# A change to a kernel

A Trainium2 kernel in raw Bass. Each change is traced through the code before it is run; then its result is given, and at the end why.

## The inputs

From the reference program:

~~~python
D_MODEL = 1024
BATCH = 1
SEQ = 512
DEPTH = 2
N_MIXERS = 2
HEAD_DIM = 64
N_HEADS = D_MODEL // HEAD_DIM
ATTN_WIDTH = N_HEADS * HEAD_DIM
ROPE_THETA = 10000.0
NORM_EPS = 1e-6
NSA_KV_HEADS = 2
NSA_GROUP = N_HEADS // NSA_KV_HEADS
NSA_KV_WIDTH = NSA_KV_HEADS * HEAD_DIM
NSA_BRANCHES = 3
CMP_LEN = 32
CMP_STRIDE = 16
CMP_HIDDEN = 256
SLC_LEN = 64
SLC_TOP = 16
WIN_LEN = 512
NSA_IN = ATTN_WIDTH + 6 * NSA_KV_WIDTH + ATTN_WIDTH + NSA_BRANCHES * N_HEADS
SLC_Q_BLOCK = 32
WIN_Q_BLOCK = 128
DIL_PATTERNS = ((128, 1), (512, 4), (2048, 16))
DIL_GROUP_HEADS = (N_HEADS - 2 * (N_HEADS // 3), N_HEADS // 3, N_HEADS // 3)
DIL_IN = 4 * ATTN_WIDTH
DIL_Q_BLOCK = 32
DEPTH_2 = 1
N_Q_HEADS = 8
N_KV_HEADS = 2
Q_PER_KV = N_Q_HEADS // N_KV_HEADS
ATTN_WIDTH_2 = N_Q_HEADS * HEAD_DIM
KV_WIDTH = N_KV_HEADS * HEAD_DIM
WINDOW = 128
ATTN_BLOCK = WINDOW
CONV_WIDTH = D_MODEL - ATTN_WIDTH_2
CONV_K = 3
IN_PROJ_WIDTH = ATTN_WIDTH_2 + 2 * KV_WIDTH + 3 * CONV_WIDTH
def setup_inputs(seed=0):
    out = dict(first_inputs(seed))
    for name, value in second_inputs(seed + 1).items():
        if name != "x":
            out[name + "_2"] = value
    return out
def setup_inputs(seed=0):
    import zlib
    import numpy as np
    out = dict(_drawn_inputs(seed))
    spreads = {}
    factors = {'norm_g': 5.637,
     'ada_b': 4.553,
     'nsa_pe_k': 8.0,
     'nsa_pe_v': 8.0,
     'nsa_ck_w1': 4.466,
     'nsa_ck_w2': 4.407,
     'norm1_g_2': 7.341,
     'q_norm_g_2': 8.0,
     'k_norm_g_2': 8.0,
     'sinks_2': 8.0,
     'attn_out_g_2': 8.0,
     'conv_out_g_2': 8.0,
     'norm2_g_2': 8.0,
     'peer_wq_2': 3.939,
     'peer_subkeys_2': 3.993,
     'peer_u_2': 4.387,
     'peer_v_2': 3.937}
    for name, (base, spread) in spreads.items():
        noise = np.random.default_rng([zlib.crc32(name.encode()), seed]).standard_normal(out[name].shape)
        drawn = base * np.exp(spread * noise) if base else spread * noise
        out[name] = jnp.asarray(drawn.astype(out[name].dtype))
    for name, factor in factors.items():
        out[name] = (out[name] * factor).astype(out[name].dtype)
    return out
~~~

## The kernel

This version passes the check below. Parts that the changes do not touch are left out, as marked.

~~~python
import math
from contextlib import ExitStack
import numpy as np
import concourse.bass as bass
from concourse import mybir
F32 = mybir.dt.float32
F32R = mybir.dt.float32r
U32 = mybir.dt.uint32
I32 = mybir.dt.int32
ALU = mybir.AluOpType
ACT = mybir.ActivationFunctionType
AX = mybir.AxisListType
P = 128
T = 512
D = 1024
TT = T // P
KD = D // P
DH = 64
# ... lines 19 to 27 left out
PH, PK, PTOP = 8, 128, 16
DIL_GROUPS = ((0, 6), (6, 11), (11, 16))
# ... lines 30 to 35 stand in the diff
             band129=2 * P, band128=2 * P, mcmp=TT * CMP_PAD, iota=P, iota16=PTOP,
             valid=TT)
CONST_FIRST = 2 * P
SMALL = dict(c=KD, c2=KD, ng0=KD, ng1=KD, fg=KD, n1g=KD, n2g=KD, adab=96, qg=1, kg=1,
             aog=4, cog=4, convw=12, sinks=NQ2, pek=16, pev=16, w2k=2 * DH, w2v=2 * DH, invf=1)
def offsets(widths):
    at, out = 0, {}
# ... lines 43 to 49 left out
def stream():
# ... lines 51 to 53 left out
    load("ada", FIRST_PIECES)
# ... lines 55 to 60 left out
    for _ in range(4):
# ... lines 62 to 66 left out
    def with_modulation(pieces, units):
        for u, name in enumerate(pieces):
# ... lines 69 to 83 left out
def build(nc, w_stream, consts_in, small_dram, x_in, pos_in, perm_in, u_in, v_in, u_rows, out, gates_dram, gelu_dram):
    ctx = ExitStack()
    with ctx:
        def sb(name, shape, dt=F32):
            return ctx.enter_context(nc.sbuf_tensor(name, shape, dt))
        def sem(name):
            return ctx.enter_context(nc.semaphore(name))
        ps = ctx.enter_context(nc.psum_tensor("ps", [P, 8, 512], F32))
# ... lines 92 to 95 left out
        mod = sb("mod", [P, 96])
        amp = sb("amp", [P, 4, KD])
        csil = sb("csil", [P, 2, KD])
# ... lines 99 to 106 left out
        def place(name, at, shape, dt=F32):
# ... lines 108 to 117 left out
        def S(name):
            a, b = SMALL_AT[name]
            return sml[:, a:b]
# ... lines 121 to 130 left out
        const_in, const_rest = sem("const_in"), sem("const_rest")
        x_loaded = sem("x_loaded")
        piece_in = [sem(f"piece_in{i}") for i in range(R)]
# ... lines 134 to 141 left out
        class Work:
            asked = FIRST_PIECES
# ... lines 144 to 147 left out
        for n, name in enumerate(STREAM):
# ... lines 149 to 152 left out
        raw_used = {}
        hi_done, lo_done = sem("hi_done"), sem("lo_done")
# ... lines 155 to 161 stand in the diff
        def used_of(n):
            return n - sum(a < n for a in ada_list)
        def ask_pieces(sp, upto):
            while Work.asked < min(upto, N_PIECES):
                n = Work.asked
                m = n - R
                if m >= FIRST_PIECES:
                    if m in split_of:
                        sp.wait_ge(lo_done, split_of[m] + 1)
                    elif m in ada_place:
                        sp.wait_ge(ada_used, ada_place[m] + 1)
                    else:
                        sp.wait_ge(piece_used, used_of(m + 1))
                sp.dma_start(ring[:, n % R, :], w_stream[n]).then_inc(piece_in[n % R], 16)
                Work.asked += 1
        def split_hi(act, n):
# ... lines 178 to 180 left out
            act.wait_ge(piece_in[n % R], 16 * (n // R + 1 - FIRST_PIECES // R))
            if i >= RS:
                act.wait_ge(piece_used, used_of(split_list[i - RS] + 1))
            act.activation(w_split[:, i % RS, 0, :], ring[:, n % R, :], ACT.Copy).then_inc(hi_done, 1)
        def split_lo(pool, n):
# ... lines 186 to 189 left out
            pool.tensor_tensor(w_split[:, i % RS, 1, :], ring[:, n % R, :],
                               w_split[:, i % RS, 0, :].bitcast(F32), ALU.subtract).then_inc(lo_done, 1)
        def piece_ready(pe, n):
# ... lines 193 to 199 left out
            pe.wait_ge(piece_in[n % R], 16 * (n // R + 1 - FIRST_PIECES // R))
# ... lines 201 to 211 left out
        def feature_group(pe, pieces, banks, src, src_ready, order=range(KD), between=None):
            w = {}
            half = KD // 2
# ... lines 215 to 220 left out
            for at in range(half):
# ... lines 222 to 228 left out
            for j in range(len(banks)):
                for at in range(half, KD):
# ... lines 231 to 246 left out
                    mm.then_inc(piece_used, 1)
        def ada_piece(dve, j, sums):
# ... lines 249 to 256 stand in the diff
                block = ring[:, piece % R, :]
# ... lines 258 to 264 stand in the diff
                dve.scalar_tensor_tensor(out=total, in0=block, scalar=c, in1=total,
                                         op0=ALU.mult, op1=ALU.add).then_inc(ada_used, 1)
        def ada_chunk(pe, chunk, sums, bank):
            pe.wait_ge(ada_used, (chunk + 1) * KD)
            for b in range(KD):
                col = chunk * KD + b
                mm = pe.matmul(ps[:, bank, col:col + 1], sums[:, chunk % sums.shape[1], b * P:(b + 1) * P],
                               C("ones")[:, 0:1], start=True, stop=True)
            mm.then_inc(ada_taken, 1)
        def ada_take(dve, chunk, bank):
            dve.wait_ge(ada_taken, chunk + 1)
            cols = slice(chunk * KD, (chunk + 1) * KD)
            dve.tensor_tensor(mod[:, cols], ps[:, bank, cols], S("adab")[:, cols], ALU.add)
        h_parts = (h_hi, h_lo)
        def tile_tokens(i):
            return slice(i * P, (i + 1) * P)
# ... lines 281 to 287 left out
            def wait(self, eng, n):
                eng.wait_ge(self.sem, self.base + n)
        shared = {}
        def since(name, n):
            s, base = shared.get(name) or (sem(name), 0)
            shared[name] = (s, base + n)
            return Since(s, base)
        def norm_parts(tag, src, dst, sq, units, bank, amps, shifts, parts=None):
            half = units // 2
# ... lines 297 to 300 left out
            def dve_squares(dve):
                for k in range(0, units, 2):
                    dve.tensor_tensor(sq[:, k, :], src[:, k, :], src[:, k, :], ALU.mult).then_inc(sq_d.sem, 1)
            def act_squares(act):
                for k in range(1, units, 2):
                    act.activation(sq[:, k, :], src[:, k, :], ACT.Square).then_inc(sq_a.sem, 1)
# ... lines 307 to 367 left out
        class ColumnNorm:
# ... lines 369 to 383 left out
            def root_table(self, act):
                act.activation(sdev[:, 0:1], C("ones")[:, 0:1], ACT.Sqrt)
            def act_square(self, act, u, added_x):
                added_x.wait(act, u + 1)
                if 3 <= u:
                    self.totaled.wait(act, (u - 2) * self.sets)
                for s in range(self.sets):
                    dst = self.total[:, s, :] if u == 0 else self.sq[:, u % 2, s, :]
# ... lines 392 to 395 left out
                    ins.then_inc(self.squared.sem, 1)
            def dve_total(self, dve, u):
# ... lines 398 to 401 left out
                for s in range(self.sets):
                    self.squared.wait(dve, u * self.sets + s + 1)
                    dve.tensor_tensor(self.total[:, s, :], self.total[:, s, :], self.sq[:, u % 2, s, :],
                                      ALU.add).then_inc(self.totaled.sem, 1)
            def pe_sums(self, pe):
                self.totaled.wait(pe, (KD - 2) * self.sets)
                for s in range(self.sets):
                    for i in range(TT):
                        pe.matmul(ps[:, 7, s * TT + i:s * TT + i + 1], self.total[:, s, tile_tokens(i)],
                                  C("ones")[:, 0:1], start=True, stop=True)
                for s in range(self.sets):
                    self.squared.wait(pe, (KD - 1) * self.sets + s + 1)
                    for i in range(TT):
                        at = (2 + s) * TT + i
                        mm = pe.matmul(ps[:, 7, at:at + 1], self.sq[:, (KD - 1) % 2, s, tile_tokens(i)],
                                       C("ones")[:, 0:1], start=True, stop=True)
                mm.then_inc(self.summed.sem, 1)
# ... lines 419 to 437 stand in the diff
                    self.varied.wait(act, s + 1)
                    act.activation(sdev[:, s * TT:(s + 1) * TT], var[:, s * TT:(s + 1) * TT],
                                   ACT.Sqrt).then_inc(self.rooted.sem, 1)
            def dve_chain(self, dve, between=None):
# ... lines 442 to 458 left out
                if self.sets == 2:
                    first = ps[:, 7, 5 * TT:6 * TT]
                    n = note("dve", dve.tensor_copy(first, cols(rstd, 0)))
                    dve.wait_ge(dve_step, n)
                    for _ in range(2):
                        n = note("dve", dve.tensor_tensor(cols(var, 1), cols(var, 1), first, ALU.mult))
# ... lines 465 to 468 left out
                    n = note("dve", dve.tensor_tensor(cols(rstd, 1), cols(rstd, 1), first, ALU.mult))
                    dve.wait_ge(dve_step, n)
                dve.sem_inc(self.inverted.sem, 1)
            def pe_spread(self, pe):
                self.inverted.wait(pe, 1)
                for s in reversed(range(self.sets)):
                    for i in range(TT):
                        mm = pe.matmul(ps[:, self.banks[s], tile_tokens(i)],
# ... lines 477 to 496 left out
            def act_upper(self, act):
                for k in range(KD):
                    self.scaled.wait(act, k + 1)
# ... lines 500 to 506 stand in the diff
        mod0_done = sem("mod0_done")
        TWO_PI = (6.28125, 0.0019350051879882812, 3.019916050561733e-07)
        ada_sum0 = area(14336, 2, PIECE)
        units2 = [*PIECES["cmp_in"], *PIECES["ksw"], *PIECES["q"], *PIECES["vsw"], *PIECES["z"]]
        with phase() as block:
# ... lines 512 to 525 stand in the diff
            def _(act):
                act.wait_ge(small_in, 16)
                for i, name in enumerate(("c", "c2")):
# ... lines 529 to 547 stand in the diff
            def _(dve):
                dve.wait_ge(small_in, 16)
                dve.wait_ge(silu_done, 2)
                def pieces(js):
                    for j in js:
                        ada_piece(dve, j, ada_sum0)
# ... lines 554 to 562 stand in the diff
            rotated, cosed = since("rope_rotated", n), since("rope_cosed", n)
            sined, roped = since("rope_sined", n), since("rope_roped", n)
# ... lines 565 to 583 left out
        def rope_direct(n, raw, t1, dst, bank, raw_ready):
            cosed, sined, roped = since("rope_cosed", n), since("rope_sined", 4 * n), since("rope_roped", n)
# ... lines 586 to 605 left out
            def wait(eng, i):
                sems[order[i]].wait(eng, sum(o == order[i] for o in order[:i + 1]))
# ... lines 608 to 624 left out
        ev2 = {who: since("evacuated_" + who, order2.count(who)) for who in ("dve", "act")}
# ... lines 626 to 640 left out
        def piece_of(u):
            return units2[u]
# ... lines 643 to 649 stand in the diff
            act.activation(k_stack[rows_of(half), 0, g], qr[rows_of(g), 0:2, :], ACT.Copy).then_inc(stack_hi, 1)
        def key_lower(pool, g, half):
            pool.tensor_tensor(k_stack[rows_of(half), 1, g], qr[rows_of(g), 0:2, :],
                               k_stack[rows_of(g), 0, g].bitcast(F32), ALU.subtract).then_inc(stack_lo, 1)
        with phase() as block:
            @block.sync
            def _(sp):
                ask_pieces(sp, PIECES["z"][-1] + 1 + R)
            @block.tensor
            def _(pe):
# ... lines 660 to 664 left out
                feature_group(pe, units2[0:2], (0, 1), h_parts, n0.done)
# ... lines 666 to 746 left out
            def _(act):
                def unit(u):
# ... lines 749 to 812 left out
            def _(pool):
# ... lines 814 to 816 left out
                n0.done.wait(pool, KD)
# ... lines 818 to 831 left out
                pool.tensor_tensor(q_first[rows_of(1)], qr[rows_of(0), 2:10, tile_tokens(FIRST)],
                                   q_first[rows_of(0)].bitcast(F32), ALU.subtract).then_inc(stack_lo, 1)
# ... lines 834 to 839 left out
            def _(dve):
# ... lines 841 to 881 left out
                def cmp_finish(i):
# ... lines 883 to 897 left out
                    for half in range(2):
                        us = slice(4 * half, 4 * half + 4)
                        ins = dve.tensor_tensor(dst[:, us, :, :],
                                                ps[:, 6 + half, :].rearrange("p (u g d) -> p u g d", g=2, d=DH),
                                                crv[:, us, :].unsqueeze(3).to_broadcast([P, 4, 2, DH]), ALU.mult)
                        if half == 0:
# ... lines 904 to 906 left out
                def modulation(first):
                    for j in (first, first + 1):
# ... lines 909 to 920 left out
                cmp_finish(3)
                ada_take(dve, 2, 0)
# ... lines 923 to 929 stand in the diff
            N = len(units)
            neg = area(work, SB, T) if sink_neg is None else sink_neg
            prt = area(work + SB * T, TB, T)
            prob = place("prob_" + tag, prob_at, [PB, T])
            pad_zero, pad_dve, pad_act = since("pad_zero", 2 * len(pads)), since("pad_dve", len(pads)), since("pad_act", len(pads))
            nmax = area(work + 3584, N)
            den = area(work + 3584 + N, N)
            s_done, neg_done, exp_done = since("att_scores", N), since("att_neg", N), since("att_exp", N)
            t_done, pv_done = since("att_transposed", N), since("att_pv", N)
            copied = [since("att_copied_act", N - N // CY), since("att_copied_dve", N // CY)]
            o_read = since("att_o_read", N // 8)
# ... lines 941 to 967 left out
            def _(pe):
                if pe_first:
                    pe_first(pe)
                for n in range(N + LP):
                    if n < N:
# ... lines 973 to 980 left out
                        if pe_ready:
                            pe_ready(pe, n)
                        for j, part in enumerate(k):
# ... lines 984 to 997 left out
                    if n >= LP:
                        m = n - LP
                        wait_copied(pe, m)
                        if m % 8 == 0 and m >= 16:
                            o_read.wait(pe, m // 8 - 1)
                        vb = units[m][3]
                        for b, v in enumerate(vb):
                            mm = pe.matmul(ps[:, 5 + (m // 8) % 2, (m % 8) * DH:(m % 8 + 1) * DH],
# ... lines 1006 to 1011 stand in the diff
                    act.activation(dst[DH:P, 1], src[DH:P], ACT.Copy).then_inc(pad_act.sem, 1)
                if act_first:
                    act_first(act)
                for n in range(N + LT):
# ... lines 1016 to 1024 left out
                    if act_filler and n < N:
                        act_filler(act, n, o_read)
            @block.vector
            def _(dve):
# ... lines 1029 to 1032 left out
                for n in range(N + LP + 1):
# ... lines 1034 to 1046 left out
                    if n > LP and (n - LP - 1) % 8 == 7:
# ... lines 1048 to 1050 left out
                        finish(dve, g, ps[:, 5 + g % 2, :].rearrange("p (h d) -> p h d", d=DH),
                               den[:, 8 * g:8 * g + 8], nmax[:, 8 * g:8 * g + 8], o_read)
            @block.gpsimd
            def _(pool):
# ... lines 1055 to 1057 left out
                if finish_pool:
                    finish_pool(pool, o_read)
                if pool_filler:
                    pool_filler(pool)
# ... lines 1062 to 1075 stand in the diff
                nsa_units.append((queries(half, i)[:, h, :], [k_stack[:, part, half, branch, 0:(i + 1) * P] for part in range(2)],
                                  C("causal")[:, T - (i + 1) * P:T],
                                  [(vs, vw)[branch][:, b, half * DH:(half + 1) * DH] for b in range(i + 1)], BIG))
        def turn_upper(act, t):
            half, i = turns[t]
            act.activation(queries(half, i)[rows_of(half)], qr[rows_of(half), 2:10, tile_tokens(i)],
                           ACT.Copy).then_inc(turn_hi, 1)
        def turn_lower(pool, t):
            half, i = turns[t]
            pool.wait_ge(turn_hi, t + 1)
            if t:
                pool.wait_ge(turn_lo, t)
# ... lines 1088 to 1100 stand in the diff
            if n % 8 == 0 and branch == 0 and (half, i) in turns:
                pe.wait_ge(turn_lo, turns.index((half, i)) + 1)
# ... lines 1103 to 1105 left out
        def nsa_finish(dve, g, o, den, nmax, o_read):
            half, branch, i = groups[g]
# ... lines 1108 to 1110 left out
            v = note("dve", dve.tensor_tensor(r, r, gate[:, i, 24 * half + 1 + branch:24 * half + 24:3], ALU.mult))
# ... lines 1112 to 1114 left out
            dve.tensor_tensor(gtmp[:, g % 2, :].rearrange("p (h d) -> p h d", d=DH), o,
                              r.unsqueeze(2).to_broadcast([P, 8, DH]), ALU.mult).then_inc(o_read.sem, 1)
        def nsa_finish_pool(pool, o_read):
# ... lines 1118 to 1120 left out
            for g, (half, branch, i) in enumerate(groups):
                o_read.wait(pool, g + 1)
                if g:
# ... lines 1124 to 1152 stand in the diff
            @block.sync
            def _(sp):
                ask_pieces(sp, at + KD + R)
            @block.tensor
            def _(pe):
# ... lines 1158 to 1160 left out
                for u in range(3, KD):
                    added_x.wait(pe, u - 2)
# ... lines 1163 to 1165 left out
            def _(dve):
                dve_before(dve)
                for u in range(KD):
                    dve.wait_ge(piece_used, used_of(at + u + 1))
                    dve.scalar_tensor_tensor(out=xT[:, u, :], in0=ps[:, 4 + u % 3, :],
                                             scalar=gate_cols[:, u:u + 1], in1=xT[:, u, :],
                                             op0=ALU.mult, op1=ALU.add).then_inc(added_x.sem, 1)
                    norm.dve_total(dve, u)
            @block.scalar
            def _(act):
# ... lines 1176 to 1178 left out
                norm.root_table(act)
                for u in range(KD):
                    if u + 3 < KD:
                        split_hi(act, at + u + 3)
                    norm.act_square(act, u, added_x)
# ... lines 1184 to 1200 left out
        with phase() as block:
            def dve5(dve):
# ... lines 1203 to 1211 left out
                dve.tensor_tensor(mod[:, 24:64], ps[:, 7, 24:64], S("adab")[:, 24:64], ALU.add).then_inc(e_mod, 1)
# ... lines 1213 to 1242 left out
        pos_i, ang, turns = area(19456, T).bitcast(I32), area(19968, T), area(16384, 2, T)
# ... lines 1244 to 1249 left out
        with phase() as block:
            @block.sync
            def _(sp):
                sp.dma_start(orders, perm_in).then_inc(orders_in, 16)
                sp.dma_start(pos_i, pos_in.partition_broadcast(P)).then_inc(pos_loaded, 16)
# ... lines 1255 to 1365 left out
        def plain_finish(dst):
            def finish(dve, g, o, den, nmax, o_read):
# ... lines 1368 to 1370 left out
                dve.tensor_tensor(dst(g), o, r.unsqueeze(2).to_broadcast([P, 8, DH]), ALU.mult).then_inc(o_read.sem, 1)
            return finish
        with phase() as block:
            dnmax, dden = attention("dil", block, dil_units, 20480, plain_finish(
# ... lines 1375 to 1377 left out
                act_filler=lambda act, n, o_read: split_hi(act, out_f + (n - 48) // 8) if n in (48, 56) else None,
# ... lines 1379 to 1402 left out
        with phase() as block:
# ... lines 1404 to 1416 left out
            def dve8(dve):
# ... lines 1418 to 1444 left out
                dve.sem_inc(f_y, 1)
# ... lines 1446 to 1478 left out
            def pe8(pe):
# ... lines 1480 to 1483 left out
                for u in range(KD):
                    if u >= 4:
                        pe.wait_ge(f_z, u - 3)
                    groups = [(0 if u < 3 else 1 if u < 5 else 2, 0, P)]
                    if u == 5:
                        groups = [(1, 0, DH), (2, DH, P)]
# ... lines 1490 to 1528 left out
        with phase() as block:
# ... lines 1530 to 1616 left out
            def _(dve):
# ... lines 1618 to 1673 left out
                dve.wait_ge(ada_taken, 11)
                dve.tensor_tensor(mod[:, 72:88], ps[:, 5, 72:88], S("adab")[:, 72:88], ALU.add).then_inc(mod_taken, 1)
# ... lines 1676 to 1689 left out
        def win_finish(dve, g, o, den, nmax, o_read):
# ... lines 1691 to 1693 left out
            dve.tensor_tensor(o10[:, g, :].rearrange("p (h d) -> p h d", d=DH), o,
                              r.unsqueeze(2).to_broadcast([P, 8, DH]), ALU.mult).then_inc(o_read.sem, 1)
# ... lines 1696 to 1715 left out
        def win_dve_first(dve):
# ... lines 1717 to 1724 left out
            dve.sem_inc(g_inv, 1)
# ... lines 1726 to 1744 left out
        def win_act_filler(act, n, o_read):
# ... lines 1746 to 1751 left out
            if n % 8 == 7 and n >= 15:
                o_read.wait(act, n // 8)
# ... lines 1754 to 1760 left out
        with phase() as block:
            def act11(act):
# ... lines 1763 to 1765 left out
                for u in range(4):
                    act.wait_ge(g_t, u + 1)
                    act.activation(h_hi[:, u, :], ps[:, u, :], ACT.Identity,
                                   scale=S("aog")[:, u:u + 1]).then_inc(g_hi, 1)
            def dve11(dve):
# ... lines 1771 to 1776 left out
                for u in range(4):
                    dve.wait_ge(g_hi, 4 + u + 1)
                    dve.scalar_tensor_tensor(out=h_lo[:, u, :], in0=ps[:, u, :], scalar=S("aog")[:, u:u + 1],
                                             in1=h_hi[:, u, :].bitcast(F32), op0=ALU.mult,
                                             op1=ALU.subtract).then_inc(g_lo, 1)
            def pe11(pe):
                pe.wait_ge(g_diag, 4)
                for u in range(4):
                    for i in range(TT):
                        mm = pe.matmul(ps[:, u, tile_tokens(i)], o10[:, i, u * P:(u + 1) * P], diag11[:, i, :],
                                       start=True, stop=True)
                    mm.then_inc(g_t, 1)
            n3 = ColumnNorm(10240, amp[:, 3, :], mod[:, 72:80], (6,))
            out_projection("g", block, out_g, Since(g_lo, 0), mod[:, 64:72], dve11, None, act11, n3,
# ... lines 1791 to 1794 left out
        ev12 = {who: since("evacuated_" + who, order12.count(who)) for who in ("dve", "act")}
        left12 = evacuated(order12, ev12)
        k_sum = sem("k_sum")
        units12, sub12 = PIECES["wq"], PIECES["subkeys"][0]
# ... lines 1799 to 1805 stand in the diff
            def _(sp):
                ask_pieces(sp, N_PIECES)
                sp.wait_ge(piece_used, used_of(units12[15] + 1))
                for m in range(RAWS):
                    sp.dma_start(t_raw[:, m, :], u_in[m]).then_inc(t_landed[m], 16)
            @block.tensor
            def _(pe):
                n3.pe_spread(pe)
                feature_group(pe, units12[0:3], (0, 1, 2), h_parts, n3.done)
                for u in range(3, 16):
                    if u >= 4:
# ... lines 1817 to 1824 stand in the diff
                        left12(pe, 15)
                        left12(pe, 14)
                    if (u - 16) % 8 == 0:
                        w = piece_ready(pe, sub12 + s)
                    for j in range(4):
                        mm = pe.matmul(ps[:, u % 4, j * P:(j + 1) * P], qp[:, s * 8 + q * 4 + j, tile_tokens(i)],
# ... lines 1831 to 1861 left out
            def _(dve):
                n3.dve_chain(dve)
                n3.dve_scale(dve)
                for u in range(1, 32, 2):
# ... lines 1866 to 1872 stand in the diff
        t_split = place("t_split", WR_AT + RAWS * PIECE, [RAWS, 2, PIECE], F32R)
        e_gel = place("e_gel", WR_AT + 3 * RAWS * PIECE, [2, NT])
# ... lines 1875 to 1917 left out
        NVB = PK // VB
        gelb = area(0, 2, VB * NT)
# ... lines 1920 to 1926 stand in the diff
        y_evac = {"act": sem("y_evac_act"), "dve": sem("y_evac_dve")}
        half_done = sem("half_done")
# ... lines 1929 to 1945 left out
        with phase() as block:
            @block.sync
            def _(sp):
                def load(m):
                    if m >= RAWS:
                        lowered(sp, m - RAWS)
                    sp.dma_start(t_raw[:, m % RAWS, :], table_tile(m)).then_inc(t_landed[m % RAWS], 16)
                def weights_load(b):
                    s = b % 2
                    for i in range(2):
                        sp.wait_ge(e_stored[i], 16 * (VB // 2) * (b + 1))
                    if b >= 2:
                        sp.wait_ge(w_lo, b - 1)
                    sp.dma_start(gelb[:, s, :].rearrange("p (e t) -> p e t", t=NT), gelu_dram[b]).then_inc(gel_in[s], 16)
                    sp.dma_start(gateb[:, s, :].rearrange("p (c n) -> p c n", c=NCH),
                                 gates_dram[:, :, b * VB * CHUNK:(b + 1) * VB * CHUNK].rearrange("c p n -> p c n")
                                 ).then_inc(gate_in[s], 16)
                for m in range(RAWS, PK + RAWS):
                    load(m)
                    if m == PK:
                        for i in range(2):
                            sp.wait_ge(stored[i], 16 * (NCH // 2))
# ... lines 1968 to 1974 left out
                for i in range(KD // 2):
                    sp.wait_ge(x_final, 2 * i + 2)
                    sp.dma_start(out[:, 2 * i:2 * i + 2, :], xT[:, 2 * i:2 * i + 2, :]).then_inc(out_stored, 16)
                sp.wait_ge(out_stored, 16 * (KD // 2))
            @block.tensor
            def _(pe):
# ... lines 1981 to 2005 left out
                def down(n):
# ... lines 2007 to 2013 left out
                    for half in range(2):
                        if half == 1 and n == PK - 1:
                            mm.then_inc(half_done, 1)
                        for i in range(TT - 1):
                            at = n % VB * NT + i * P
                            for v, w in HI_LO:
                                mm = pe.matmul(ps[:, 2 * i + half, :], w_split[:, b % 2, w, at:at + P],
# ... lines 2021 to 2026 stand in the diff
                mm.then_inc(h_turned, 1)
                for n in range(PK):
# ... lines 2029 to 2044 left out
                    mm.then_inc(y_turned, 1)
# ... lines 2046 to 2052 stand in the diff
                def gelu(n):
                    act.wait_ge(t_done, n + 1)
# ... lines 2055 to 2063 left out
                def selection(i):
                    act.wait_ge(t_tr, i)
                    act.activation(selT[:, :, tile_tokens(i)], ps[:, i % 2, 0:3 * P].rearrange("p (a b) -> p a b", b=P),
# ... lines 2067 to 2079 left out
                for m in range(RAWS):
                    upper(m)
                for n in range(PK):
                    gelu(n)
                    upper(n + RAWS)
# ... lines 2085 to 2114 left out
            def _(pool):
                def lower(m):
                    pool.wait_ge(t_hi, m + 1)
                    pool.tensor_tensor(t_split[:, m % RAWS, 1, :], t_raw[:, m % RAWS, :],
                                       t_split[:, m % RAWS, 0, :].bitcast(F32), ALU.subtract).then_inc(t_lo, 1)
# ... lines 2120 to 2159 left out
            def _(dve):
# ... lines 2161 to 2258 left out
                                          selT[:, 2, t + s:t + s + 1], ALU.is_equal, ALU.mult).then_inc(hot, 1)
                    paced(1.64)
# ... lines 2261 to 2267 stand in the diff
                def weight_lower(b):
                    s = b % 2
# ... lines 2270 to 2272 left out
                def table_lower(m):
                    dve.wait_ge(t_hi, m + 1)
                    dve.tensor_tensor(t_split[:, m % RAWS, 1, :], t_raw[:, m % RAWS, :],
                                      t_split[:, m % RAWS, 0, :].bitcast(F32), ALU.subtract).then_inc(t_lo_dve, 1)
# ... lines 2277 to 2284 left out
                        dve.scalar_tensor_tensor(out=acc, in0=vrows[j % NBV], scalar=w_tok[:, j:j + 1], in1=acc,
                                                 op0=ALU.mult, op1=ALU.add).then_inc(v_added, 1)
# ... lines 2287 to 2292 stand in the diff
                    hots(q)
                while Pace.dots < SLOTS:
# ... lines 2295 to 2320 left out
                for k in range(KD):
                    dve.wait_ge(y_turned, k + 1)
                    dve.scalar_tensor_tensor(out=xT[:, k, :], in0=ps[:, (6, 0, 2, 4)[k % 4], :],
                                             scalar=mod[:, 88 + k:89 + k], in1=xT[:, k, :],
# ... lines 2325 to 2333 left out
        at = k % chunks * cols
# ... lines 2335 to 2465 left out
~~~

## The check

Each version is built for the chip and then run in the instruction-level simulator with its race detector on. The run must end, and the outputs must be finite and agree with the reference within bounds. A version can fail by a data race, a semaphore race, a deadlock, NaN or inf, wrong values, a read of memory that it has not written, or a refusal by the build. The simulator fills memory that was never written with NaN and refuses most reads of bytes that still belong to an earlier tile. The race detector takes semaphore waits and drains, with what follows from them, as order. Queue order serves between TensorE's matmuls and transposes, except in the row-tile case below; on another engine it does not order a compute instruction's write after an earlier compute instruction's read, whatever the distance. It also counts as data races, when nothing orders them, two engines on one PSUM bank and 32-partition quadrant, reads included; two matmuls from different row tiles of one tiling mode into one bank and quadrant; and two Pool instructions in which different Q7 cores both read or both write the same 16 partitions, the cores being counted from each operand's start partition. A wait on an engine's compute instruction covers its earlier compute instructions. Most reads of SBUF or PSUM bytes last written under another tensor's name are refused, padding included.

## Change 1, to the kernel above

~~~diff
--- before.py
+++ after.py
@@ -30,6 +30,8 @@
 R = 4
 RS = 3
 FIRST_PIECES = 16
+FIRST_GROUPS = (1, 1, 2, 3, 3, 3, 2, 1)
+BY_PE = 8
 PIECE = KD * P
 CHUNK = 48
 CONST = dict(ident=P, ones=P, rot=P, bones=P, cos=T, sin=T, causal=T, causal16=P,
@@ -155,7 +157,8 @@
         ada_list = PIECES["ada"]
         ada_place = {n: i for i, n in enumerate(ada_list)}
         ada_used = sem("ada_used")
-        first_in = [sem(f"first_in{i}") for i in range(FIRST_PIECES // 2)]
+        first_in = [sem(f"first_in{i}") for i in range(len(FIRST_GROUPS))]
+        first_of = [i for i, n in enumerate(FIRST_GROUPS) for _ in range(n)]
         first_at = [place(f"first{j}", at, [PIECE])[:, :] for j, at in enumerate(
             [HR_AT + i * PIECE for i in range(8)] + [8192 + i * PIECE for i in range(6)] + [16384, 17408])]
         ada_taken = sem("ada_taken")
@@ -249,8 +252,11 @@
             piece, chunk, k = ada_list[j], j // KD, j % KD
             which = int(chunk >= 6)
             c = csil[:, which, k:k + 1]
+            if j == BY_PE:
+                dve.sem_inc(ada_used, 1)
+                return
             if j < FIRST_PIECES:
-                dve.wait_ge(first_in[j // 2], 32)
+                dve.wait_ge(first_in[first_of[j]], 16 * FIRST_GROUPS[first_of[j]])
                 block = first_at[j]
             else:
                 dve.wait_ge(piece_in[piece % R], 16 * (piece // R + 1 - FIRST_PIECES // R))
@@ -258,7 +264,7 @@
             total = sums[:, chunk % sums.shape[1], :]
             if k == 0 and chunk >= 2:
                 dve.wait_ge(ada_taken, chunk - 1)
-            if k == 0:
+            if k == 0 or j == BY_PE + 1:
                 dve.tensor_scalar(total, block, c, None, ALU.mult).then_inc(ada_used, 1)
             else:
                 dve.wait_ge(ada_used, j)
@@ -419,19 +425,13 @@
             def act_squares_stored(self, act):
                 for k in range(KD):
                     act.activation(self.sq[:, k, :], xT[:, k, :], ACT.Square).then_inc(self.squared.sem, 1)
-            def pool_total_stored(self, pool):
-                for k in range(1, KD - 1):
-                    self.squared.wait(pool, k + 1)
-                    if k >= 2:
-                        sq_added.wait(pool, k - 1)
-                    pool.tensor_tensor(self.sq[:, 0, :], self.sq[:, 0, :], self.sq[:, k, :], ALU.add).then_inc(sq_added.sem, 1)
             def pe_sums_stored(self, pe):
-                sq_added.wait(pe, KD - 2)
                 self.squared.wait(pe, KD)
                 for i in range(TT):
-                    for k, at in ((0, i), (KD - 1, 2 * TT + i)):
+                    for k in range(KD):
+                        at = i if k < KD - 1 else 2 * TT + i
                         mm = pe.matmul(ps[:, 7, at:at + 1], self.sq[:, k, tile_tokens(i)], C("ones")[:, 0:1],
-                                       start=True, stop=True)
+                                       start=(k == 0 or k == KD - 1), stop=(k >= KD - 2))
                 mm.then_inc(self.summed.sem, 1)
             def act_root(self, act):
                 for s in range(self.sets):
@@ -500,7 +500,6 @@
                     act.activation(h_hi[:, k, :], ntmp[:, k, :], ACT.Identity,
                                    bias=self.shifts[:, k:k + 1]).then_inc(self.upper.sem, 1)
         nsq, ntmp = area(0, KD, T), area(KD * T, KD, T)
-        sq_added = since("added_x", KD - 2)
         n0 = ColumnNorm(0, amp[:, 0, :], mod[:, 0:8], (5,), stored=True)
         small_in = sem("small_in")
         silu_done = sem("silu_done")
@@ -512,14 +511,11 @@
             @block.sync
             def _(sp):
                 sp.dma_start(sml[:, :], small_dram).then_inc(small_in, 16)
-                def first(js):
-                    for j in js:
-                        sp.dma_start(first_at[j], w_stream[ada_list[j]]).then_inc(first_in[j // 2], 16)
-                first(range(4))
                 for k in range(0, KD, 4):
                     sp.dma_start(xT[:, k:k + 4, :], x_in[:, k:k + 4, :]).then_inc(x_loaded, 16)
                 sp.dma_start(cst[:, 0:CONST_FIRST], consts_in[:, 0:CONST_FIRST]).then_inc(const_in, 16)
-                first(range(4, FIRST_PIECES))
+                for j in range(FIRST_PIECES):
+                    sp.dma_start(first_at[j], w_stream[ada_list[j]]).then_inc(first_in[first_of[j]], 16)
                 ask_pieces(sp, FIRST_PIECES + R)
                 sp.dma_start(cst[:, CONST_FIRST:CONST_W], consts_in[:, CONST_FIRST:CONST_W]).then_inc(const_rest, 16)
             @block.scalar
@@ -529,19 +525,26 @@
                     act.activation(csil[:, i, :], S(name), ACT.Silu).then_inc(silu_done, 1)
                 act.wait_ge(x_loaded, 32)
                 n0.act_squares_stored(act)
+                act.wait_ge(const_in, 16)
+                n0.root_table(act)
                 n0.act_root(act)
                 split_hi(act, units2[0])
                 split_hi(act, units2[1])
             @block.gpsimd
             def _(pool):
-                n0.pool_total_stored(pool)
+                pool.wait_ge(ada_used, 2 * KD)
                 split_lo(pool, units2[0])
                 split_lo(pool, units2[1])
             @block.tensor
             def _(pe):
                 pe.wait_ge(const_in, 16)
                 n0.pe_sums_stored(pe)
-                ada_chunk(pe, 0, ada_sum0, 6)
+                pe.wait_ge(first_in[first_of[BY_PE]], 16 * FIRST_GROUPS[first_of[BY_PE]])
+                pe.wait_ge(silu_done, 1)
+                for b in range(KD):
+                    pe.matmul(ps[:, 4, 32 + b:33 + b], first_at[BY_PE][:, b * P:(b + 1) * P],
+                              csil[:, 0, BY_PE - KD:BY_PE - KD + 1], start=True, stop=True)
+                ada_chunk(pe, 0, ada_sum0, 4)
                 n0.pe_spread(pe)
                 ada_chunk(pe, 1, ada_sum0, 6)
             @block.vector
@@ -554,9 +557,13 @@
                 pieces(range(11))
                 n0.dve_chain(dve, lambda: pieces(range(11, 13)))
                 pieces(range(13, FIRST_PIECES))
+                dve.wait_ge(ada_taken, 1)
+                dve.tensor_tensor(mod[:, 0:8], ps[:, 4, 0:8], S("adab")[:, 0:8], ALU.add).then_inc(mod0_done, 1)
+                dve.tensor_tensor(mod[:, 8:16], ps[:, 4, 32:40], S("adab")[:, 8:16], ALU.add).then_inc(mod0_done, 1)
+                dve.wait_ge(mod0_done, 2)
                 dve.wait_ge(ada_taken, 2)
-                dve.tensor_tensor(mod[:, 0:16], ps[:, 6, 0:16], S("adab")[:, 0:16], ALU.add).then_inc(mod0_done, 1)
-                dve.wait_ge(mod0_done, 1)
+                dve.tensor_tensor(mod[:, 8:16], ps[:, 6, 8:16], mod[:, 8:16], ALU.add).then_inc(mod0_done, 1)
+                dve.wait_ge(mod0_done, 3)
                 dve.scalar_tensor_tensor(out=amp[:, 0, :], in0=mod[:, 8:16], scalar=1.0, in1=S("ng0"),
                                          op0=ALU.add, op1=ALU.mult).then_inc(mod0_done, 1)
         def rope_parts(tag, n, raw, t1, t2, dst, cos, sin, bank0, raw_ready):
@@ -643,7 +650,7 @@
         k_stack = place("k_stack", 0, [2, 2, 2, T], F32R)
         q_first = place("q_first", 4096, [8, P], F32R)
         stack_hi, stack_lo, turn_hi, turn_lo = sem("stack_hi"), sem("stack_lo"), sem("turn_hi"), sem("turn_lo")
-        FIRST, NEXT, ORDER_LAST = 2, (0, 3, 1), (2, 0, 1, 3)
+        FIRST, NEXT = 3, (2, 1, 0)
         def rows_of(g):
             return slice(g * DH, (g + 1) * DH)
         def key_upper(act, g, half):
@@ -923,7 +930,7 @@
         def attention(tag, block, units, work, finish, finish_pool=None, pe_filler=None, dve_filler=None, ask=0,
                       pads=(), pad_units=1, prob_at=WR_AT,
                       act_filler=None, pool_filler=None, pe_first=None, act_first=None, dve_first=None, sink_neg=None,
-                      pe_ready=None):
+                      pe_ready=None, pe_last=None):
             LT, LP = 3, 5
             CY = 4
             SB, PB, TB = 3, 4, 3
@@ -1006,6 +1013,8 @@
                                            prt[:, m % TB, b * P:(b + 1) * P], v,
                                            start=(b == 0), stop=(b == len(vb) - 1))
                         mm.then_inc(pv_done.sem, 1)
+                if pe_last:
+                    pe_last(pe)
             @block.scalar
             def _(act):
                 for dst, src in pads:
@@ -1062,14 +1071,13 @@
             return nmax, den
         q_lower = place("q_lower", HR_AT + 8 * T, [8, T], F32R)
         q_second = place("q_second", HR_AT + 2 * T, [8, P], F32R)
-        groups = [(half, branch, i) for half in range(2) for branch in range(2)
-                  for i in (ORDER_LAST if half and branch else (FIRST,) + NEXT)]
-        turns = [(0, i) for i in NEXT] + [(1, i) for i in (FIRST,) + NEXT]
+        groups = [(half, branch, i) for half in range(2) for i in ((FIRST,) + NEXT if half == 0 else range(TT))
+                  for branch in range(2)]
+        turns = [(0, i) for i in NEXT] + [(1, i) for i in range(TT)]
         def queries(half, i):
             if half == 0:
                 return q_first if i == FIRST else q_lower[:, :, tile_tokens(i)]
-            at = ((FIRST,) + NEXT).index(i)
-            return (q_second, q_first, q_lower[:, :, tile_tokens(NEXT[0])], q_lower[:, :, tile_tokens(NEXT[1])])[at]
+            return (q_second, q_first, q_lower[:, :, tile_tokens(NEXT[0])], q_lower[:, :, tile_tokens(NEXT[1])])[i]
         nsa_units = []
         for half, branch, i in groups:
             for h in range(8):
@@ -1088,13 +1096,11 @@
             q = queries(half, i)
             pool.tensor_tensor(q[rows_of(1 - half)], qr[rows_of(half), 2:10, tile_tokens(i)],
                                q[rows_of(half)].bitcast(F32), ALU.subtract).then_inc(turn_lo, 1)
-        TURN_AT = {1: 1, 4: 2, 18: 3, 48: 4, 56: 5, 64: 6}
-        def nsa_act_first(act):
-            turn_upper(act, 0)
+        TURN_AT = {1: 0, 3: 1, 6: 2, 18: 3, 28: 4, 44: 5, 60: 6}
         def nsa_act_filler(act, n, o_read):
             if n in TURN_AT:
-                if n >= 48:
-                    o_read.wait(act, n // 8 - 1)
+                if n >= 28:
+                    o_read.wait(act, 2 * (TURN_AT[n] - 3))
                 turn_upper(act, TURN_AT[n])
         def nsa_pe_ready(pe, n):
             half, branch, i = groups[n // 8]
@@ -1124,29 +1130,34 @@
                     pool.wait_ge(added, g)
                 dst = ot[:, i, half * 512:(half + 1) * 512]
                 pool.tensor_tensor(dst, dst, gtmp[:, g % 2, :], ALU.add).then_inc(added, 1)
-                if g in (1, 4, 5, 6):
-                    t = 3 if g == 1 else g
+                if g in (1, 2, 4, 6):
+                    t = {1: 3, 2: 4, 4: 5, 6: 6}[g]
                     pool.wait_ge(added, g + 1)
                     turn_lower(pool, t)
                     pool.wait_ge(turn_lo, t + 1)
         ada_sum = place("ada_sum", HR_AT + 4 * T, [2, PIECE])
         NSA_ADA = 5 * KD
-        ada_pace, ada_after, due = [40 * b / 310 for b in range(5)], [], 1e-6
-        for unit in nsa_units:
-            due += ada_pace[len(unit[3])]
+        ada_pace, ada_after, due = (0, 0, 0.36, 0.5, 0.6), [], 0.0
+        blocks = [len(unit[3]) for unit in nsa_units]
+        for n, b in enumerate(blocks):
+            if n >= 3 and min(blocks[n:n + 4]) >= 2:
+                due += ada_pace[b]
             ada_after.append(min(int(due), NSA_ADA))
         assert ada_after[-1] == NSA_ADA
         def ada_dve(dve, n):
             for j in range(ada_after[n - 1] if n else 0, ada_after[n]):
                 ada_piece(dve, 3 * KD + j, ada_sum)
+        def ada_pe_last(pe):
+            for chunk in range(3, 5):
+                ada_chunk(pe, 3 + chunk, ada_sum, 7)
         def ada_pe(pe, n):
-            for chunk in range(5):
+            for chunk in range(3):
                 last = (chunk + 1) * KD - 1
                 if n == min(next(i for i, a in enumerate(ada_after) if a > last) + 2, len(nsa_units) - 1):
                     ada_chunk(pe, 3 + chunk, ada_sum, 7)
         with phase() as block:
             attention("nsa", block, nsa_units, WORK, nsa_finish, nsa_finish_pool, ada_pe, ada_dve,
-                      ada_list[8 * KD - 1] + 1 + R, act_first=nsa_act_first, act_filler=nsa_act_filler, pe_ready=nsa_pe_ready)
+                      ada_list[8 * KD - 1] + 1 + R, act_filler=nsa_act_filler, pe_ready=nsa_pe_ready, pe_last=ada_pe_last)
         def out_projection(tag, block, at, ready, gate_cols, dve_before, pe_before, act_before, norm,
                            pool_before=None, split_before=0, order=range(KD), between=None):
             added_x = since("added_x", KD)
@@ -1799,7 +1810,7 @@
         ada_sum12 = area(16384, 1, PIECE)
         RAWS = 3
         t_raw = place("t_raw", WR_AT, [RAWS, PIECE])
-        t_landed = first_in[0:RAWS]
+        t_landed = [first_in[i] for i in (0, 1, 7)]
         scv = scs.rearrange("p (s q) k -> p s (q k)", q=4)
         with phase() as block:
             @block.sync
@@ -1817,8 +1828,6 @@
                         left12(pe, u - 4)
                     feature_unit(pe, units12[u], u % 4, h_parts)
                 for u in range(16, 32):
-                    if u == 16:
-                        ada_chunk(pe, 11, ada_sum12, 5)
                     left12(pe, u - 4)
                     s, i, q = (u - 16) // 8, (u - 16) // 2 % 4, u % 2
                     if u == 16:
@@ -1866,7 +1875,6 @@
                     for j in {5: range(0, 4), 7: range(4, 8)}.get(u, ()):
                         ada_piece(dve, 11 * KD + j, ada_sum12)
                     out12(dve, "dve", u)
-                ada_take(dve, 11, 5)
         NT = T - P
         NB, NBV = 3, 6
         SLOTS = PH * PTOP
@@ -1920,7 +1928,7 @@
         gateb = area(2 * VB * NT, 2, VB * NT)
         vrows = [area(8192 + i * PIECE, PIECE) for i in range(NBV)]
         w_split = place("w_split2", 14336, [2, 2, VB * NT], F32R)
-        gel_in, gate_in = first_in[3:5], first_in[5:7]
+        gel_in, gate_in = [first_in[i] for i in (2, 6)], first_in[3:5]
         vrow_in = [Since(row_in[i], 16 * row_at.count(i)) for i in range(NBV)]
         weighed, w_hi, w_lo, v_added = sem("weighed"), sem("w_hi"), sem("w_lo"), sem("v_added")
         y_tok = area(0, TT, D)
@@ -2021,6 +2029,7 @@
                                                t_split[:, m % RAWS, v, half * 512:(half + 1) * 512],
                                                start=(n + v + w == 0), stop=(n == PK - 1 and v == 1))
                     mm.then_inc(t_done, 1)
+                ada_chunk(pe, 11, ada_sum12, 2)
                 pe.wait_ge(h_ready, 1)
                 for k in range(KD):
                     mm = pe.transpose(ps[:, 4 + k // 4, k % 4 * P:(k % 4 + 1) * P], h_sum[:, k, :], ident)
@@ -2046,7 +2055,7 @@
             @block.scalar
             def _(act):
                 def upper(m):
-                    act.wait_ge(t_landed[m % RAWS], 16 * (m // RAWS + 3))
+                    act.wait_ge(t_landed[m % RAWS], 16 * (m // RAWS + 2))
                     if m >= RAWS:
                         act.wait_ge(t_done, m - RAWS + 1)
                     act.activation(t_split[:, m % RAWS, 0, :], t_raw[:, m % RAWS, :], ACT.Copy).then_inc(t_hi, 1)
@@ -2261,7 +2270,7 @@
                 def weigh(b):
                     s = b % 2
                     dve.wait_ge(gel_in[s], 16 * (b // 2 + 3))
-                    dve.wait_ge(gate_in[s], 16 * (b // 2 + 3))
+                    dve.wait_ge(gate_in[s], 16 * (b // 2 + 4))
                     gel = gelb[:, s, :].rearrange("p (e c t) -> p e c t", e=VB, t=CHUNK)
                     dve.tensor_tensor(gel, gel, gateb[:, s, :].rearrange("p (c e t) -> p e c t", e=VB, t=CHUNK),
                                       ALU.mult).then_inc(weighed, 1)
@@ -2287,6 +2296,7 @@
                 step(dve.tensor_copy(ps[:, 3, 0:P], C("iota")))
                 dve.tensor_tensor(h_sum, h_hi[:, :, 0:P].bitcast(F32), h_lo[:, :, 0:P].bitcast(F32),
                                   ALU.add).then_inc(h_ready, 1)
+                ada_take(dve, 11, 2)
                 for i in range(TT):
                     topk(i)
                 for q in range(QUADS):
~~~

### Trace

1. The diff, hunk by hunk.
- Constants: `FIRST_GROUPS`, `BY_PE = 8`. `first_in` keeps 8 semaphores, now one per group.
- `ada_piece`: j = 8 becomes a bare `dve.sem_inc(ada_used, 1)`, and j = 9 starts the chunk 1 sum.
- Stored norm: the Pool totals go, and TensorE accumulates the squares in bank 7. `sq_added` is removed.
- First phase: load order, `root_table` on ACT, a Pool wait, PE product for piece 8 in bank 4, new `mod` adds.
- NSA: `FIRST`/`NEXT`, `groups`, `turns`, `queries`, `TURN_AT`, Pool turns, ada pacing, `pe_last`.
- Last phases: `t_landed`, `gel_in`, `gate_in` and their wait values. Chunk 11 moves to the expert phase, bank 2.

2. Group counts. 1+1+2+3+3+3+2+1 = 16. The map is j 0→0, 1→1, 2–3→2, 4–6→3, 7–9→4, 10–12→5, 13–14→6, 15→7. Every wait asks for the whole group (48 for j = 7..9), so no partial count of DMAs in flight is trusted.

3. Reuse of these semaphores. `t_landed` takes groups 0, 1, 7, base 16, and `16 * (m // RAWS + 2)` is 32 for m = 0. `gel_in` takes 2 and 6, base 32, first wait 48. `gate_in` takes 3 and 4, base 48, first wait 64. All agree.

4. PE product. Output [128,1] = piece 8 transposed times `csil[:, 0, 0]`; chunk 1, k = 0 needs exactly that column. `silu_done >= 1` covers the first Silu, and `first_in[4] >= 48` covers the piece. Columns 32..39 of bank 4 are disjoint from 0..7. A start flag clears bits and not data, and each column is complete, so nothing is lost. DVE reads bank 4 after `ada_taken >= 1`, and chunk 1 goes to bank 6. No printed PE write to bank 4 follows in this phase.

5. Squares. Per i, k = 0 starts, k = 1..6 add, then k = 7 starts column 8+i. The group at column i is closed before that start clears the bank's bits. `squared.wait(pe, KD)` covers all eight squares. Values hold. With `sq_added` gone, `added_x` begins its later uses at base 0, which is consistent.

6. `ada_used` around j = 8. Does `pe.wait_ge(ada_used, 8)` still mean that j = 7 has finished? DVE issues j = 7 after `wait_ge(ada_used, 7)`, and then the bare `sem_inc`. The Trainium skill's PSUM page says that an increment on a sequencer-only instruction can fire while the earlier engine instruction is in flight. Then 7 + 1 = 8 is reached without j = 7, and `ada_chunk(pe, 0, ...)` may read `sums[:, 0]` during its last addition. No wait stands between the two; the `inverted` increment in `dve_chain` does have `dve.wait_ge(dve_step, n)` before it. This stays an exposure unless the simulator completes `sem_inc` behind j = 7. From j = 10 on, the waits need every increment: 8 + 1 + 1 = 10 for j = 10.

7. The `mod` adds. Columns 0:8 and 8:16 are written, `mod0_done >= 2` is awaited, bank 6 is added in place, `>= 3` is awaited, and then `amp` is written. Each read has its wait.

8. ACT in the first phase. Order: eight squares, `wait_ge(const_in, 16)`, `root_table`, `act_root`. `root_table` writes `sdev[:, 0:1]` and increments nothing. `act_root` waits `varied >= 1` and writes `sdev[:, 0:4]`, which contains column 0. Does `varied` cover the first write? `varied` follows from DVE, from PE's `summed`, from `squared >= 8`, and all eight squares come before `root_table` on ACT. So that chain does not include `root_table`. `const_in` comes from a DMA and also precedes it. In `out_projection`, `root_table` comes before the `act_square` calls, so the squares' increments cover it; here the order is reversed. Two writes of `sdev[:, 0]` are left with ACT queue order only, and queue order is taken as order only for TensorE.

9. `pool.wait_ge(ada_used, 16)` needs all 16 increments, and nothing in DVE's pieces depends on Pool's split. No cycle.

10. NSA turns. Groups 0–7 are half 0 with i = 3,3,2,2,1,1,0,0; groups 8–15 are half 1 with i = 0,0,1,1,2,2,3,3. Turn 3 fills `q_second`. Turn 4 rewrites `q_first` (groups 0, 1) after `o_read >= 2`. Turn 5 rewrites tile 2 (groups 2, 3) after 4. Turn 6 rewrites tile 1 (groups 4, 5) after 6. Each old reader is covered.

11. Pool turns. t = 3,4,5,6 come after g = 1,2,4,6, and need ACT at n = 18, 28, 44, 60. ACT at n = 28 needs group 1, whose last unit is 15. At n = 60 it needs group 5, last unit 47. No circular wait shows.

12. Ada pacing. n = 3..15 gives 7.8, to 31 15.8, to 44 20.48, units 80..95 26.24, to 111 34.24, to 127 43.84. Capped at 40, the assertion holds. Local chunks 0, 1, 2 are taken at n = 18, 34, 91. Local chunk 4 needs `ada_taken >= 6`, given by chunk 2 at n = 91, before piece 32. `pe_last` takes the other two.

13. Chunk 11. `ada_sum12` is read by PE before `h_ready`, and DVE's `ada_take` precedes `topk`. Columns 88..95 of bank 2 are added to `mod` before their use at the end. Other early users of that area and bank are in lines left out.

14. Weighing. Value changes, counts and turns close. Step 8 leaves an overlapping ACT write pair that nothing orders on any schedule, early in the first phase. Step 6 is a second exposure, dependent on how `sem_inc` is modelled. The likeliest first report is a data race on `sdev`, with some doubt whether write after write on one engine is reported.

Verdict before the run: it fails with a data race (chance of passing: 36 in 100).

### Result

The version failed with a semaphore race.

~~~text
SemaphoreRace: PE (I-174) waits for semaphore $111 ada_used >= 8, which can be met by DVE (I-201) (incremented it to 1), DVE (I-204) (incremented it to 2), DVE (I-207) (incremented it to 3), DVE (I-210) (incremented it to 4), DVE (I-213) (incremented it to 5), DVE (I-216) (incremented it to 6), DVE (I-219) (incremented it to 7), DVE (I-222) (incremented it to 8) and also by DVE (I-201) (incremented it to 1), DVE (I-204) (incremented it to 2), DVE (I-207) (incremented it to 3), DVE (I-210) (incremented it to 4), DVE (I-213) (incremented it to 5), DVE (I-216) (incremented it to 6), DVE (I-219) (incremented it to 7), DVE (I-222) (incremented it to 8), DVE (I-223) (incremented it to 9), DVE (I-225) (incremented it to 10): on hardware the wait may pass after either.
~~~

## Why change 1 failed

Another version passed the same check. Against the failing version:

~~~diff
--- before.py
+++ after.py
@@ -253,6 +253,7 @@
             which = int(chunk >= 6)
             c = csil[:, which, k:k + 1]
             if j == BY_PE:
+                dve.wait_ge(ada_used, j)
                 dve.sem_inc(ada_used, 1)
                 return
             if j < FIRST_PIECES:
@@ -525,8 +526,6 @@
                     act.activation(csil[:, i, :], S(name), ACT.Silu).then_inc(silu_done, 1)
                 act.wait_ge(x_loaded, 32)
                 n0.act_squares_stored(act)
-                act.wait_ge(const_in, 16)
-                n0.root_table(act)
                 n0.act_root(act)
                 split_hi(act, units2[0])
                 split_hi(act, units2[1])
~~~

The fault is in the `j == BY_PE` branch of `ada_piece`. Piece 8 now does only `dve.sem_inc(ada_used, 1)`, with no wait before it. The multiply-add for j = 7, I-222 by its count of 8, carries its increment on an engine instruction. The bare increment, I-223, need not come after that instruction completes. Piece 9 is a `tensor_scalar` (I-225), and its branch has no `dve.wait_ge(ada_used, j)` either.

`ada_chunk(pe, 0, ...)` waits for `ada_used >= 8`. Seven completions and the bare increment already make 8 while j = 7 may be in flight. The checker therefore cannot tie the wait to the first eight increments alone, and names the set up to 10 as the alternative. The rule behind the message, where every increment is 1 as here: an increment that a wait does not count must be ordered after the wait or after the increments that the wait counts.

The added `dve.wait_ge(ada_used, j)`, with j = 8, holds the bare increment, and piece 9 behind it, until the first eight have arrived. This is a cure, since the value 8 then means that chunk 0's sum is complete.

A chip could be harmed. The Trainium skill's PSUM page says that a sequencer-only increment can fire with earlier engine work in flight, so PE could read `sums[:, 0]` before its last addition lands (not run).

The trace in hindsight. Step 6 found the right lines: 7 + 1 = 8 without j = 7, with no wait between. It then left this as an exposure "unless the simulator completes `sem_inc` behind j = 7", and the last step placed it second. The skill page it had just cited says that the chip does not give that order, and the contrast it drew with `dve.wait_ge(dve_step, n)` before `dve.sem_inc(self.inverted.sem, 1)` pointed the same way. The checker reports this as a semaphore race, not as the data race of the verdict.

Step 8 took queue order as order only for TensorE, and the last step called the two ACT writes of `sdev[:, 0]` unordered on any schedule, with some doubt whether such a pair is reported. The stated check denies queue order to a write after an earlier read; it does not spell out write after write, so ranking this pair as the likeliest report rested on an assumption. The report names no such race. The passing version removes this `root_table` call and its `const_in` wait, so no run shows whether that pair would fail.

To carry over. When a compute instruction that carried a semaphore increment is replaced by a bare `sem_inc`, check that a wait or an explicit drain on the engine first covers its own earlier increments of that semaphore; otherwise another engine's wait for the count can pass before the work is done.
